# A change to a kernel

A Trainium2 kernel in raw Bass. Each change is traced through the code before it is run; then its result is given, and at the end why.

## The inputs

From the reference program:

~~~python
D_MODEL = 2048
BATCH = 1
SEQ = 256
DEPTH = 1
D_INNER_A = 3 * D_MODEL // 2
HEAD_DIM_A = 64
N_HEADS_A = D_INNER_A // HEAD_DIM_A
N_GROUPS_A = 8
HEADS_PER_GROUP = N_HEADS_A // N_GROUPS_A
D_STATE_A = 128
CONV_A = 4
CHUNK = 256
CONV_DIM_A = D_INNER_A + 2 * N_GROUPS_A * D_STATE_A
D_S5 = D_MODEL // 2
S5_GROUP = 16
N_GROUPS_S5 = D_S5 // S5_GROUP
S5_STATE = 64
D_FF = 256 * ((8 * D_MODEL // 3 + 255) // 256)
CONV_FFN = 3
EPS = 1e-6
DT_MIN = 1e-3
DT_MAX = 1e-1
EIG_MAX = -1e-4
IN_COLS = D_INNER_A + CONV_DIM_A + N_HEADS_A + D_S5 + 2 * D_MODEL
kernel_name = "hybrid_ssd_s5_gated_convffn"
~~~

The reference program's inputs, by name, type and shape:

~~~text
x: float32 [1, 256, 2048]
norm_mix_w: float32 [1, 2048]
w_in: float32 [1, 2048, 13360]
conv_a_w: float32 [1, 4, 5120]
conv_a_b: float32 [1, 5120]
dt_bias: float32 [1, 48]
a_log: float32 [1, 48]
d_a: float32 [1, 48]
norm_a_w: float32 [1, 3072]
w_proj_a: float32 [1, 3072, 2048]
s5_lam_re: float32 [1, 64, 64]
s5_lam_im: float32 [1, 64, 64]
s5_log_dt: float32 [1, 64]
s5_b_re: float32 [1, 64, 64, 16]
s5_b_im: float32 [1, 64, 64, 16]
s5_c_re: float32 [1, 64, 16, 64]
s5_c_im: float32 [1, 64, 16, 64]
s5_d: float32 [1, 1024]
w_s5_glu: float32 [1, 1024, 4096]
w_out: float32 [1, 2048, 2048]
norm_ffn_w: float32 [1, 2048]
w_up: float32 [1, 2048, 11264]
conv_ffn_w: float32 [1, 3, 11264]
conv_ffn_b: float32 [1, 11264]
w_down: float32 [1, 5632, 2048]
norm_final_w: float32 [2048]
~~~

## The kernel

This version passes the check below. Parts that the changes do not touch are left out, as marked.

~~~python
import math
from contextlib import ExitStack
import numpy as np
import concourse.bass as bass
from concourse import mybir
F32, F32R, I32 = mybir.dt.float32, mybir.dt.float32r, mybir.dt.int32
ALU, ACTF = mybir.AluOpType, mybir.ActivationFunctionType
ds = bass.ds
P = 128
L = 256
D_MODEL, D_INNER, D_S5, D_FF = 2048, 3072, 1024, 5632
HEADS, GROUPS = 48, 8
HPG = HEADS // GROUPS
# ... lines 14 to 16 left out
EPS, EIG_MAX = 1e-6, -1e-4
KT = D_MODEL // P
S5T = 32
RING = 4
UNIT = 4 * 256
# ... lines 22 to 29 stand in the diff
    N_UNITS += _g * _q
    if _n in TOKEN_MAJOR:
        N_CHUNKS += _g // 2
    elif _n in MIXED:
# ... lines 34 to 37 left out
PARM = {}
_at = 0
for _n, _w in (("norm_mix", 16), ("norm_ffn", 16), ("norm_final", 16), ("norm_a", 24), ("d_a", 24),
               ("conv_a_w", 160), ("conv_a_b", 40), ("conv_f_w", 264), ("conv_f_b", 88), ("s5_d", 8)):
# ... lines 42 to 48 stand in the diff
TWO_PI = 6.2831850
class Tally:
    def __init__(self, eng, sem):
        self.eng, self.sem, self.n, self.i, self.per, self.start = eng, sem, 0, None, 0, 0
    def enter(self, i, per, first=0):
        self.i, self.per, self.first, self.start = i, per, first, self.n
    def leave(self, turns):
        assert self.n - self.start == self.per, f"{self.n - self.start} steps in a turn, not {self.per}"
        self.i, self.n = None, self.start + (turns - self.first) * self.per
    def begun(self, ins):
        ins.then_inc(self.sem, 1)
        self.n += 1
    def hold(self, but=0):
        n = self.n - but
        self.eng.wait_ge(self.sem, n if self.i is None else self.i * self.per + (n - self.first * self.per))
# ... lines 64 to 66 left out
def build_program(nc, a, out):
    ctx = ExitStack()
    with ctx:
        base = nc.sbuf_base + -nc.sbuf_base % 64
        room = nc.sbuf_usable_end - base
        K = 1024
        def at(name, shape, dt, off):
            size = 4 * math.prod(shape[1:])
            assert off + size <= room, (name, off, size, room)
            return nc.alloc_sbuf_tensor_at(name, shape, dt, offset=base + off)
        raw = at("raw", [P, RING, UNIT], F32, 0)
        whi = at("whi", [P, RING, UNIT], F32R, 16 * K)
        wlo = at("wlo", [P, RING, UNIT], F32R, 32 * K)
# ... lines 80 to 82 left out
        vn = at("vn", [P, KT, L], F32, 80 * K)
        nw = at("nw", [P, KT, 2 * L], F32R, 80 * K)
        ff = at("ff", [P, 60, 2 * L], F32R, 48 * K)
# ... lines 86 to 134 left out
        C = W + 21 * K
# ... lines 136 to 138 left out
        tsum = at("tsum", [P, 2, L], F32, C + 2048)
# ... lines 140 to 147 left out
        def comes_late(name, i, r):
            return name == "bc" and i == 1 and r in (2, 3)
        parm = at("parm", [P, N_PARM], F32, C + 6208)
        rs = at("rs", [P, L], F32, C + 8832)
# ... lines 152 to 157 stand in the diff
        dtp = at("dtp", [P, 3], F32, C + 10624)
        scr = nc.dram_tensor("decay_rows", (HEADS, ML), F32).ap()
        merged_at = nc.dram_tensor("merged_blocks", (2, 4, 32, 4, 128), F32).ap()
        tokens_at = nc.dram_tensor("token_blocks", (2, 4, 32, 4, 192), F32).ap()
        blocks_at = nc.dram_tensor("up_blocks", (4, 32, 4, 256), F32).ap()
        psum = ctx.enter_context(nc.psum_tensor("psum", [P, 8, 512], F32))
        BU = [psum[:, 4 + r, :].rearrange("p (k n) -> p k n", k=2) for r in range(4)]
        YS5, YS5_LAST = psum[:, 2, 0:L], psum[:, 5, 0:L]
        CB = psum[:, 6, 0:ML]
# ... lines 167 to 174 stand in the diff
        x_in, w_in = [[sem(f"{n}{k}") for k in range(4)] for n in ("x_in", "w_in")]
        parm_in, s5_in, h_in, out_done, scr_w = map(sem, ("parm_in", "s5_in", "h_in", "out_done", "scr_w"))
        dec_in = [sem("dec_in0"), sem("dec_in1")]
        hi_ready, lo_ready, unit_used, hsum_ready, sum_ready = map(
            sem, ("hi_ready", "lo_ready", "unit_used", "hsum_ready", "sum_ready"))
        dve_step, act_step, pool_step, const_ready = map(sem, ("dve_step", "act_step", "pool_step", "const_ready"))
        c_in, parm_rest, b0_in, b_in = map(sem, ("c_in", "parm_rest", "b0_in", "b_in"))
        xsq_sum, xwhi_ready, xwlo_ready, hw_ready, hwhi_ready, hwlo_ready = map(
            sem, ("xsq_sum", "xwhi_ready", "xwlo_ready", "hw_ready", "hwhi_ready", "hwlo_ready"))
        xsq_ready, sq_ready, sqacc_ready, ns_ready, rs_ready, v_ready, vhi_ready, vlo_ready = map(
            sem, ("xsq_ready", "sq_ready", "sqacc_ready", "ns_ready", "rs_ready", "v_ready", "vhi_ready", "vlo_ready"))
        dtp_in, dt_in, dt_exp, dt_row, dt_inv = map(
            sem, ("dtp_in", "dt_in", "dt_exp", "dt_row", "dt_inv"))
        wdt_in, wdt_ready, dts_ready, dt_half, dt_sum, dt_scaled = map(
            sem, ("wdt_in", "wdt_ready", "dts_ready", "dt_half", "dt_sum", "dt_scaled"))
        s5_square, s5_inv, s5p_ready, u_ready, iota_ready, angm_ready = map(
            sem, ("s5_square", "s5_inv", "s5p_ready", "u_ready", "iota_ready", "angm_ready"))
        ubs_ready, rot_free, bu_used, modulus_ready, state_ready, state_in = map(
            sem, ("ubs_ready", "rot_free", "bu_used", "modulus_ready", "state_ready", "state_in"))
        th_ready, sincos, bu_ready, ang_ready, tab_ready, x5_ready, y5_ready, cz_ready, y5_out, y5_gelu, y5_hi, y5_lo = map(
            sem, ("th_ready", "sincos", "bu_ready", "ang_ready", "tab_ready", "x5_ready", "y5_ready", "cz_ready",
                  "y5_out", "y5_gelu", "y5_hi", "y5_lo"))
        tap_ready = sem("tap_ready")
        z_done, conv_done, xbc_done, cb_ready, scan_ready, exp_ready, m_ready, y_ready = map(
            sem, ("z_done", "conv_done", "xbc_done", "cb_ready", "scan_ready", "exp_ready",
                  "m_ready", "y_ready"))
# ... lines 201 to 207 stand in the diff
            sem, ("ysum_ready", "yz_ready", "ysq_ready", "yns_ready", "yrs_ready", "yv_ready", "yhi_ready", "ylo_ready"))
        ga_sig, gb_sig, glu_sig, m_sum, m_hi, m_lo, conv2_done, silu2_done, f_sum, f_hi, f_lo = map(
            sem, ("ga_sig", "gb_sig", "glu_sig", "m_sum", "m_hi", "m_lo", "conv2_done", "silu2_done", "f_sum",
                  "f_hi", "f_lo"))
        up_free, up_turned, cpad4_ready = map(sem, ("up_free", "up_turned", "cpad4_ready"))
        up_written, up_read = map(sem, ("up_written", "up_read"))
        out_free, out_turned, out_added, down_free, down_turned, down_added = map(
            sem, ("out_free", "out_turned", "out_added", "down_free", "down_turned", "down_added"))
        gate_free, proj_free, glu_free, m_turned, m_written, m_read = map(
            sem, ("gate_free", "proj_free", "glu_free", "m_turned", "m_written", "m_read"))
        block = ctx.enter_context(nc.Block())
        def col(name, n):
            return parm[:, ds(n + PARM[name], 1)]
        def group_bank(g):
            if GROUP0["out"] <= g < GROUP0["down"]:
                return 2 + 2 * (g - GROUP0["out"])
            return 2 * (g % 2)
        def sums(g, half):
            b = group_bank(g)
            return psum[:, b:b + 2, half * L:half * L + L]
        def chunk_banks(name, c):
            b = 2 * ((CHUNK0[name] + c) % 2)
            return psum[:, b:b + 2, :]
# ... lines 231 to 234 left out
        def _(sp):
# ... lines 236 to 255 left out
            def up_write(c):
                sp.wait_ge(up_free, c + 1)
                for q in range(4):
                    sp.dma_start(blocks_at[:, :, q, :].rearrange("j p x -> p j x"),
                                 flat[32 * q:32 * q + 32, :, :, :, :].rearrange("p j s t b -> p j (s t b)")
                                 ).then_inc(up_written, 16)
            def up_fetch(c):
                sp.wait_ge(up_written, c * 64 + 64)
                sp.dma_start(quad[:, :, :, :, :].rearrange("p q s t b -> p (q s t b)"),
                             blocks_at.rearrange("j p q x -> (j p) (q x)")).then_inc(up_read, 16)
# ... lines 266 to 290 left out
            for name in list(PHASES)[1:]:
                groups, quads, per = PHASES[name]
                if name == "zx":
                    sp.dma_start(parm[:, KT:], a["parm"][:, KT:]).then_inc(parm_rest, 16)
                    sp.dma_start(craw[:, :, :, :], a["s5_c"]).then_inc(c_in, 16)
                if name == "bc":
                    for j in range(groups * quads):
                        n = UNIT0[name] + j
                        sp.wait_ge(lo_ready, n - RING + 1)
                        sp.dma_start(raw[:, n % RING, :], a["w_bc"][j]).then_inc(w_in[n % RING], 16)
                    continue
                if name == "up":
                    w = a["w_up"].rearrange("(c g q) p (h n) -> c q h p g n", g=2, q=quads, h=2)
                    def up_units(i):
                        for j in range(4 * quads):
                            n, c, q, half = UNIT0[name] + j, j // (2 * quads), j % (2 * quads) // 2, j % 2
                            sp.wait_ge(lo_ready, i * (4 * quads) + (n - RING + 1))
# ... lines 308 to 310 left out
                            if not (isinstance(i, int) and i == 0):
                                if j % 8 == 2:
                                    up_write(i * 2 + (c - 2))
                                if j % 8 == 3:
                                    up_fetch(i * 2 + (c - 2))
                    up_units(0)
                    up_units(1)
                    with sp.Fori(2, groups // 4) as i:
                        up_units(i)
                    continue
                if name in TOKEN_MAJOR:
                    w = a["w_" + name].rearrange("(c g q) p (h n) -> c q h p g n", g=2, q=quads, h=2)
                    for j in range(groups * quads):
                        n, c, q, half = UNIT0[name] + j, j // (2 * quads), j % (2 * quads) // 2, j % 2
                        sp.wait_ge(lo_ready, n - RING + 1)
# ... lines 326 to 331 stand in the diff
                            if j in (6, 11):
                                first_tokens_fetch(j // 11)
                    continue
                if name in MIXED:
                    w = a["w_" + name].rearrange("(c g q) p (h n) -> c q h p g n", g=2, q=quads, h=2)
                    for j in range(groups * quads):
                        n, c, q, half = UNIT0[name] + j, j // (2 * quads), j % (2 * quads) // 2, j % 2
                        sp.wait_ge(lo_ready, n - RING + 1)
                        if c < 3:
                            sp.dma_start(raw[:, n % RING, :].rearrange("p (g n) -> p g n", g=2), w[c, q, half]
                                         ).then_inc(w_in[n % RING], 16)
# ... lines 343 to 352 stand in the diff
                        n = UNIT0[name] + j
                        sp.wait_ge(lo_ready, i * (per * quads) + (n - RING + 1))
                        at_j = 4 + j if name == "u" else j
# ... lines 356 to 358 left out
                        if name == "u" and 2 <= j < 10:
                            if j == 2:
                                sp.wait_ge(const_ready, 3)
                            r, g = (j - 2) // 2, j % 2
# ... lines 363 to 372 stand in the diff
            G = nc.gpsimd
            nc.gpsimd.memset(ones[:, :], 1.0).then_inc(const_ready, 1)
            nc.gpsimd.memset(dtp[:, :], 0.0).then_inc(const_ready, 1)
            nc.gpsimd.memset(bz[:, :, :], 0.0).then_inc(const_ready, 1)
            def load_b(blk):
                for r in range(4):
                    for g in range(2):
                        row = 32 * r + 16 * g
                        pool.dma_start(bz[row:row + 16, :, 64 * g:64 * g + 64],
                                       a["s5_b"][ds(blk * 8 + (2 * r + g), 1), :, :, :]
                                       .rearrange("o c k n -> (o c) k n")).then_inc(b_in, 16)
            def load_decay(g, half):
                rows = scr[ds(g * HPG + half * HALF, HALF), :]
                pool.dma_start(dec[half][:, :, :], rows.rearrange("(o h) n -> o h n", o=1).to_broadcast([P, HALF, ML])
                               ).then_inc(dec_in[half], 16)
# ... lines 388 to 406 left out
            def mul(to, x, y, op=ALU.mult):
                step.done(G.tensor_tensor(to, x, y, op))
# ... lines 409 to 555 left out
            pool.wait_ge(unit_used, UNIT0["out"])
# ... lines 557 to 559 left out
            pool.wait_ge(unit_used, UNIT0["out"] + 4)
            step.done(nc.gpsimd.memset(ident_end[:, :], 0.0))
            nc.gpsimd.affine_select(out=ident_end[:, :], in_=ident_end[:, :], compare_op=ALU.not_equal, fill=1.0,
                                    base=0, pattern=[[-1, P]], channel_multiplier=1).then_inc(ident_ready, 1)
            for n in range(2):
                pool.wait_ge(ns_ready, n + 1)
                if n == 0:
                    pool.wait_ge(glu_free, 8)
# ... lines 568 to 583 stand in the diff
            fn = nc.scalar.activation
            def split_hi(n, ahead=0):
                s = n % RING
                act.wait_ge(w_in[s], ahead * (16 // RING) + 16 * (n // RING + 1))
                if n >= RING:
                    act.wait_ge(unit_used, ahead + (n - RING + 1))
                fn(whi[:, s, :], raw[:, s, :], ACTF.Copy).then_inc(hi_ready, 1)
            def take_hsum(g, end, gi=0, ui=0):
                act.wait_ge(unit_used, ui + end)
                if g:
                    act.wait_ge(sum_ready, gi + g)
                fn(hsum[:, :, :], sums(g, 1), ACTF.Copy).then_inc(hsum_ready, 1)
            def root(count, to, nth, ns=NS):
                fn(rs[:, :], ns, ACTF.Ln, bias=EPS, scale=1.0 / count).then_inc(ns_free, 1)
                act.wait_ge(ns_free, nth)
                fn(rs[:, :], rs[:, :], ACTF.Exp, scale=-0.5).then_inc(to, 1)
# ... lines 600 to 602 left out
            def squares(c):
                act.wait_ge(x_in[c], 16)
                fn(xsq[:, c], xin[:, 4 * c:4 * c + 4, :], ACTF.Square).then_inc(xsq_ready, 1)
            def weighed_hi(k):
                fn(nw[:, k, 0:L], xin[:, k, :], ACTF.Identity, scale=col("norm_mix", k)).then_inc(xwhi_ready, 1)
            act.dma_start(parm[:, 0:KT], a["parm"][:, 0:KT]).then_inc(parm_in, 16)
# ... lines 609 to 611 left out
            for c in range(4):
                act.wait_ge(x_in[c], 16)
                for half, done in ((0, half_hi), (1, hi_ready)):
# ... lines 615 to 618 left out
                    fn(whi[:, c, w], raw[:, c, w], ACTF.Copy).then_inc(done, 1)
# ... lines 620 to 624 left out
            def group_hsum(name, i, r):
                _, per, quads, u0, g0 = phase(name)
                take_hsum(g0 + r, u0 + (r + 1) * quads, i * per, i * (per * quads))
            def normed_hi(c):
                act.wait_ge(v_ready, c + 1)
                fn(act16[:, 4 * c:4 * c + 4, 0:L], xin[:, 4 * c:4 * c + 4, :], ACTF.Copy).then_inc(vhi_ready, 1)
# ... lines 631 to 637 left out
            for r in range(1, 4):
                for j in range(4):
# ... lines 640 to 645 left out
                    if r == 2 and j == 3:
                        act.wait_ge(th_ready, 1)
                        fn(s5p[:, 9, :], s5k[:, 0, :], ACTF.Sin, scale=TWO_PI).then_inc(sincos, 1)
                        fn(s5p[:, 10, :], s5k[:, 0, :], ACTF.Sin, scale=TWO_PI / 2).then_inc(sincos, 1)
# ... lines 650 to 660 left out
            def sines(k, count):
# ... lines 662 to 666 left out
                fn(tab[k][:, 0:2, :], ang[:, 1:2, :].to_broadcast([P, 2, L]), ACTF.Sin, scale=-TWO_PI,
                   bias=TWO_PI / 4).then_inc(tab_ready, 1)
            def group_tap(name, i, r):
                _, per, quads, u0, g0 = phase(name)
# ... lines 671 to 676 left out
                for t in range(2):
# ... lines 678 to 681 left out
                    ins = fn(to.rearrange("p o n -> p (o n)"), cpad[:, t, 3:3 + L], ACTF.Identity,
                             scale=col("conv_a_w", q * 4 + 3), bias=col("conv_a_b", q))
                ins.then_inc(tap_ready, 1)
            def group_silu(name, i, r):
                _, per, quads, u0, g0 = phase(name)
# ... lines 687 to 701 left out
            def late_tap(g):
                act.wait_ge(sum_ready, phase("bc")[4] + g + 1)
                for t in range(2):
                    ins = fn(bc_of(g, t), bc[:, g, t, :], ACTF.Identity,
                             scale=col("conv_a_w", (24 + 2 * g + t) * 4 + 3), bias=col("conv_a_b", 24 + 2 * g + t))
# ... lines 707 to 711 left out
            def mixer_turn(name, i, blk, prev):
                _, per, quads, u0, g0 = phase(name)
                start = prev[0] == "u"
                for r in range(per):
# ... lines 716 to 718 left out
                    last = name == "bc" and i == 1 and r == per - 1
# ... lines 720 to 750 left out
            def gate_turn(i, prev, last=False):
# ... lines 752 to 757 left out
                def tokens(g, k):
                    act.wait_ge(x_read if g > 1 else first_read, 16 * (g - 1) if g > 1 else 16 * g + 16)
                    for hd in range(HPG):
                        a = hd % 2 * 2
                        ins = fn(xtok[:, k, 64 * hd:64 * hd + 64].rearrange("p (a i) -> p a i", a=2),
                                 xraw[g][:, a:a + 2, k, hd // 2, :], ACTF.Identity,
                                 scale=dtt[:, k, g * HPG + hd:g * HPG + hd + 1])
# ... lines 765 to 867 left out
            def squares_of(pair, nth):
                act.wait_ge(sqacc_ready, nth)
                fn(sq[:, :, :], h[:, 2 * pair:2 * pair + 2, :], ACTF.Square).then_inc(sq_ready, 1)
            def out_tail(s):
# ... lines 872 to 875 left out
                if s in after:
# ... lines 877 to 879 left out
                    else:
                        act.wait_ge(sum_ready, GROUP0["out"] + (pair - 5))
# ... lines 882 to 895 left out
            def take_blocks(c, cc):
                act.wait_ge(unit_used, c * 8 + (UNIT0["up"] + 8))
# ... lines 898 to 906 left out
            def ff_hi(c, skip):
                act.wait_ge(f_sum, c + 1)
                fn(ff[:, ds(c * 2 + skip, 2), 0:L], fsum[:, :, 0, :], ACTF.Copy).then_inc(f_hi, 1)
# ... lines 910 to 937 left out
            def up_end(j):
                if j < 8:
                    up_step(j, N_UP - 1, 1, N_UP - 2, KT)
                else:
                    up_step(j - 8, None, 0, N_UP - 1, KT)
            for s in range(88):
                if s < 88 - RING:
                    split_hi(UNIT0["down"] + s + RING)
# ... lines 946 to 948 left out
                if c >= 0 and j < 7:
                    parts = (0, 3, 6, 8, 10, 12, 14, 16)
                    if c and j == 0:
                        act.wait_ge(down_turned, c)
                    quadrants(quad_down, "down", c, parts[j], parts[j + 1], down_free)
# ... lines 954 to 975 stand in the diff
            V = nc.vector
            def split_lo(n, ahead=0):
                s = n % RING
                dve.wait_ge(hi_ready, ahead + (n + 1))
                V.tensor_tensor(wlo[:, s, :], raw[:, s, :], whi[:, s, :], ALU.subtract).then_inc(lo_ready, 1)
            def add_halves(to, g, gi=0):
                dve.wait_ge(hsum_ready, gi + (g + 1))
                V.tensor_tensor(to, sums(g, 0), hsum[:, :, :], ALU.add).then_inc(sum_ready, 1)
            def wide_rs(n):
                return rs[:, :].rearrange("p (o n) -> p o n", o=1).to_broadcast([P, n, L])
# ... lines 986 to 989 left out
            def mul(to, x, y, op=ALU.mult):
                step.done(V.tensor_tensor(to, x, y, op))
# ... lines 992 to 996 left out
            for c in range(4):
                for half, ready, done in ((0, half_hi, half_lo), (1, hi_ready, lo_ready)):
# ... lines 999 to 1002 left out
                    V.tensor_tensor(wlo[:, c, w], raw[:, c, w], whi[:, c, w], ALU.subtract).then_inc(done, 1)
            dve.wait_ge(wdt_in, 64)
            V.tensor_tensor(wdt[:, :, :], wdt[:, :, :], parm[:, 0:KT].rearrange("p (k o) -> p k o", o=1)
                            .to_broadcast([P, KT, 64]), ALU.mult).then_inc(wdt_ready, 1)
# ... lines 1007 to 1029 left out
            def dt_inverse():
                dve.wait_ge(dt_exp, 2)
                step.done(V.tensor_scalar(dtd[0:DT, :], dte[0:DT, :], 2.0, None, ALU.add))
                V.reciprocal(dtd[0:DT, :], dtd[0:DT, :]).then_inc(dt_inv, 1)
            def normed(c):
# ... lines 1035 to 1037 left out
                ins.then_inc(v_ready, 1)
# ... lines 1039 to 1046 left out
            def u_scaled(r):
                dve.wait_ge(sum_ready, u_group(r) + 1)
# ... lines 1049 to 1128 left out
            def conv_pair(to, tile, taps, w, b, ready, tap_done=False, frm=cpad, only=None):
                for k in only or range(taps - (2 if tap_done else 1), -1, -1):
                    off = 3 - (taps - 1) + k
# ... lines 1132 to 1147 left out
            def group_sums(name, i, r):
                _, per, quads, u0, g0 = phase(name)
# ... lines 1150 to 1157 left out
            def group_conv(name, i, r):
                _, per, quads, u0, g0 = phase(name)
# ... lines 1160 to 1204 left out
            def mixer_turn(name, i, blk, prev):
                _, per, quads, u0, g0 = phase(name)
                start = prev[0] == "u"
                for r in range(per):
# ... lines 1209 to 1211 left out
                    last = name == "bc" and i == 1 and r == per - 1
# ... lines 1213 to 1340 left out
            def proj_turn(c):
# ... lines 1342 to 1352 left out
                dve.wait_ge(unit_used, u0 + 12)
                dve.wait_ge(ga_sig, c + 1)
                V.tensor_tensor(gates[:, c, :, :], chunk_banks("proj", c), gates[:, c, :, :], ALU.mult
                                ).then_inc(proj_free, 1)
            for c in range(4):
                proj_turn(c)
            def merge(c):
                val_gate = chunk_banks("glu", c).rearrange("p t (g v n) -> p t g v n", g=2, v=2)
                dve.wait_ge(glu_sig, c + 1)
                V.tensor_tensor(hsum[:, :, :].rearrange("p t (g n) -> p t g n", g=2), val_gate[:, :, :, 0, :],
                                tsum[:, :, :].rearrange("p t (g n) -> p t g n", g=2), ALU.mult).then_inc(glu_free, 1)
# ... lines 1364 to 1395 left out
            def weigh_h(g):
# ... lines 1397 to 1400 left out
                else:
                    dve.wait_ge(sum_ready, GROUP0["out"] + (g - 5))
                for t in range(2):
                    ins = V.tensor_scalar(hw[:, t, :], h[:, ds(g * 2 + t, 1), :].rearrange("p o n -> p (o n)"),
# ... lines 1405 to 1433 stand in the diff
                    dve.wait_ge(added, c)
                V.transpose(to[:, :, :], quad[:, :, :, :, :].rearrange("p s t q b -> p s (t q b)")
                            ).then_inc(turned, 1)
# ... lines 1437 to 1441 left out
            def residual(name, r):
                g = GROUP0[name] + (r - 6)
                hg = h[:, 2 * r:2 * r + 2, :]
                dve.wait_ge(hsum_ready, g + 1)
                mul(hg, hg, hsum[:, :, :], ALU.add)
                V.tensor_tensor(hg, sums(g, 0), hg, ALU.add).then_inc(sum_ready, 1)
# ... lines 1448 to 1525 left out
            def up_end(j):
                if j < 8:
                    up_step(j, N_UP - 1, N_UP - 2, KT)
                else:
                    up_step(j - 8, None, N_UP - 1, KT)
            for s in range(88):
                if s < 88 - RING:
                    split_lo(UNIT0["down"] + s + RING)
                if s < 16:
                    up_end(s)
                c, j = s // 22 - 1, s % 22
                if c >= 0 and j == 7:
                    turn_chunk(c, quad_down, turned_down, down_free, down_turned, down_added)
                    add_chunk(c, turned_down, down_turned, down_added)
# ... lines 1540 to 1558 stand in the diff
            def unit(name, r, q, act, i=0):
                groups, quads, per = PHASES[name]
                n, g = UNIT0[name] + r * quads + q, GROUP0[name] + (r - 6 if name in MIXED else r)
                if name != "u0":
                    pe.wait_ge(lo_ready, i * (per * quads) + (n + 1))
# ... lines 1564 to 1571 stand in the diff
                for k in range(4):
                    row = 4 * q + k
# ... lines 1574 to 1580 stand in the diff
                        return slice(k * L + t * P, k * L + t * P + P)
                    for t in tiles:
                        mm(psum[:, b + t, :], whi[:, s, cols(t)], x, start=first, stop=False)
# ... lines 1584 to 1589 stand in the diff
                if j == 0 and name == "up":
                    if isinstance(i, int):
                        if c == 0:
                            pe.wait_ge(sum_ready, GROUP0["out"] + 1)
                        else:
                            pe.wait_ge(out_free, 3)
                    else:
                        pe.wait_ge(up_free, i * 2 + (c - 1))
                elif j == 0 and name == "down":
                    if c < 2:
                        pe.wait_ge(up_free, N_UP - 1 + c)
                    else:
                        pe.wait_ge(down_free, c - 1)
                elif j == 0 and name == "out" and c == 2:
                    pe.wait_ge(out_free, 1)
                elif j == 0:
                    at_c = CHUNK0[name] + c
                    if at_c < 2:
                        pe.wait_ge(sum_ready, GROUP0["gate"] - 1 + at_c)
# ... lines 1609 to 1626 stand in the diff
                return ins
            pe.wait_ge(const_ready, 1)
            for k in range(17):
                mm(WARM, ones[:, :], ones[:, :], start=True, stop=True)
            for q in range(4):
                unit("u0", 0, q, nw)
            pe.wait_ge(wdt_ready, 1)
            for k in range(KT):
                ins = mm(DTS[64 * (k % 2):64 * (k % 2) + 64], wdt[:, k, :], xin[:, k, :], start=k < 2, stop=k >= KT - 2)
            ins.then_inc(dts_ready, 1)
            unit("u", 0, 0, nw)
# ... lines 1638 to 1664 left out
            def mixer_turn(name, i, blk, prev):
                for r in range(4):
                    for q in range(4):
# ... lines 1668 to 1672 left out
                        if r == 0 and q == (0 if prev is None else 1):
                            s5_drive(blk, prev is None)
                            if prev is not None:
                                pe.wait_ge(sum_ready, prev * 4 + (GROUP0["zx"] + 4))
# ... lines 1677 to 1682 left out
            def group_squares(g):
                pe.wait_ge(ysum_ready, g + 1)
                if g:
                    pe.wait_ge(ns_free, g + 1)
# ... lines 1687 to 1689 left out
            def gate_turn(i, prev):
                def heads(half):
                    pe.wait_ge(m_ready, i * 2 + (half + 1))
# ... lines 1693 to 1701 left out
                def cb(g):
# ... lines 1703 to 1705 left out
                    mm(CB[:, L:ML], b[:, P:L], c[:, P:L], start=True, stop=True).then_inc(cb_ready, 1)
# ... lines 1707 to 1724 left out
                if prev is not None:
                    for j in range(6 if i == 1 else 5, 8):
                        unit_tokens("gate", i, j, act16)
            for i in range(GROUPS):
                gate_turn(i, i - 1 if i else None)
            for c in range(4):
                for j in range(12):
                    if c == 0:
                        pe.wait_ge(ylo_ready, (2 * j + 1) // TPG + 1)
                    unit_tokens("proj", c, j, y_hl)
                    if c == 0 and j == 0:
                        group_squares(GROUPS - 1)
            pe.wait_ge(y5_lo, 1)
# ... lines 1738 to 1768 stand in the diff
                        pe.wait_ge(m_lo, j + 1)
                    unit_tokens("out", c, j, act16)
            for r in (6, 7):
                for q in range(4):
                    unit("out", r, q, act16)
            for c in range(2):
                for j in range(8):
                    if c == 0:
                        pe.wait_ge(hwlo_ready, j + 1)
                    unit_tokens("up", c, j, nw)
                    if c == 0 and j == 7:
                        pe.wait_ge(sqacc_ready, 9)
                        ones_sum([sqacc[:, k, :] for k in range(2)]).then_inc(ns_ready, 1)
            with pe.Fori(1, N_UP // 2) as i:
                for c in range(2):
                    for j in range(8):
                        unit_tokens("up", c, j, nw, i)
            for c in range(3):
                for j in range(22):
# ... lines 1788 to 1811 stand in the diff
    w = w.reshape(rows // 512, 4, P, cols // 256, 256).transpose(3, 0, 2, 1, 4)
    return np.ascontiguousarray(w).reshape(-1, P, UNIT)
def _pairs(x, y, width=P):
    lead = x.shape[:-1]
# ... lines 1816 to 1821 left out
def kernel(**inputs):
# ... lines 1823 to 1827 left out
    z, x, b, c, dt, u, gate = (w_in[:, cut[k]:cut[k + 1]] for k in range(7))
    glu, up = v["w_s5_glu"][0], v["w_up"][0]
# ... lines 1830 to 1861 left out
~~~

## The check

Each version is built for the chip and then run in the instruction-level simulator with its race detector on. The run must end, and the outputs must be finite and agree with the reference within bounds. A version can fail by a data race, a semaphore race, a deadlock, NaN or inf, wrong values, a read of memory that it has not written, or a refusal by the build. The simulator fills memory that was never written with NaN and refuses most reads of bytes that still belong to an earlier tile.

## Change 1, to the kernel above

~~~diff
--- before.py
+++ after.py
@@ -22,8 +22,8 @@
 ML = L + P
 PHASES = {"u0": (1, 4, 1), "u": (3, 4, 3), "zx": (24, 4, 4), "bc": (8, 4, 4), "gate": (16, 4, 2),
           "proj": (8, 6, 2), "glu": (16, 2, 2), "out": (8, 4, 2), "up": (44, 4, 2), "down": (8, 11, 4)}
-TOKEN_MAJOR = ("gate", "proj", "glu", "up")
-MIXED = ("out", "down")
+TOKEN_MAJOR = ("gate", "proj", "glu", "up", "down")
+MIXED = ("out",)
 UNIT0, GROUP0, CHUNK0, N_UNITS, N_ALL, N_CHUNKS = {}, {}, {}, 0, 0, 0
 for _n, (_g, _q, _b) in PHASES.items():
     UNIT0[_n], GROUP0[_n], CHUNK0[_n] = N_UNITS, N_ALL, N_CHUNKS
@@ -42,7 +42,8 @@
     PARM[_n] = _at
     _at += _w
 N_PARM = _at
-PIECES = [(0, 1), (1, 2)] + [(k, k + 2) for k in range(2, KT, 2)]
+PIECES = [(0, 4), (4, 8), (8, 12)]
+LAST_UNITS = 4
 N_UP = PHASES["up"][0] // 2
 LOG2E, LN2_HI, LN2_LO = 1.4426950408889634, 0.693359375, -2.12194440054690583e-4
 MAGIC = 12582912.0
@@ -152,6 +153,11 @@
         sq = at("sq", [P, 2, L], F32, 185 * K)
         sqacc = at("sqacc", [P, 2, L], F32, 187 * K)
         rcol = at("rcol", [P, 2, 1], F32, 184 * K)
+        partial = at("partial", [P, 2, 1], F32, 192 * K)
+        total = at("total", [P, 2, 1], F32, 192 * K + 32)
+        diag = at("diag", [P, 2, P], F32, 189 * K)
+        squared = at("squared", [P, 2, 4 * P], F32, 96 * K)
+        h_tok = at("h_tok", [P, 2, 4 * P], F32, 193 * K - 64)
         ident_end = at("ident_end", [P, P], F32, 184 * K + 64)
         ones = at("ones", [P, P], F32, C + 9856)
         s5k = at("s5k", [P, 2, S5T], F32, C + 10368)
@@ -167,8 +173,8 @@
         YY = [psum[:, 7, 0:L], psum[:, 7, L:2 * L], psum[:, 4, 0:L]]
         NS, GROUP_NS, WARM = psum[:, 7, 0:L], psum[:, 5, 0:L], psum[:, 6, 0:P]
         DTS = psum[:, 4, 0:L]
-        SUM_T, ROOT_T = psum[:, 4:6, 0:1], psum[:, 6, 0:L]
-        LAST = psum[:, 7, 0:L]
+        SUM_T, ROW = psum[:, 4, 0:2].rearrange("p (t o) -> p t o", o=1), [psum[:, b, 0:P] for b in (5, 4)]
+        TURNED = [psum[:, 6 + t, :].rearrange("p (k n) -> p k n", k=4) for t in range(2)]
         DTT = psum[:, 4:7:2, ML:ML + HEADS]
         def sem(name):
             return ctx.enter_context(nc.semaphore(name))
@@ -201,7 +207,9 @@
         half_hi, half_lo = sem("half_hi"), sem("half_lo")
         x_blocks, x_written, x_read, first_written, first_read, xtok_ready, dtt_ready = map(
             sem, ("x_blocks", "x_written", "x_read", "first_written", "first_read", "xtok_ready", "dtt_ready"))
-        ns_free, late_sum, late_h = map(sem, ("ns_free", "late_sum", "late_h"))
+        ns_free, end_sum, h_tok_ready, partial_ready, total_ready = map(
+            sem, ("ns_free", "end_sum", "h_tok_ready", "partial_ready", "total_ready"))
+        diag_ready, turned_ready, v_last = map(sem, ("diag_ready", "turned_ready", "v_last"))
         ident_ready, sum_t_ready, root_ready, inv_ready, row_ready = map(
             sem, ("ident_ready", "sum_t_ready", "root_ready", "inv_ready", "row_ready"))
         ysum_ready, yz_ready, ysq_ready, yns_ready, yrs_ready, yv_ready, yhi_ready, ylo_ready = map(
@@ -326,6 +334,10 @@
                         sp.dma_start(raw[:, n % RING, :].rearrange("p (g n) -> p g n", g=2), w[c, q, half]
                                      ).then_inc(w_in[n % RING], 16)
                         merged_moves(n)
+                        if name == "down" and j in (2, 10):
+                            up_write(N_UP - 2 + j // 8)
+                        if name == "down" and j in (3, 11):
+                            up_fetch(N_UP - 2 + j // 8)
                         if name == "gate":
                             if j in (3, 9):
                                 first_tokens_write(j // 9)
@@ -343,10 +355,6 @@
                         else:
                             sp.dma_start(raw[:, n % RING, :], a["w_" + name][j]).then_inc(w_in[n % RING], 16)
                         merged_moves(n)
-                        if name == "down" and j in (2, 10):
-                            up_write(N_UP - 2 + j // 8)
-                        if name == "down" and j in (3, 11):
-                            up_fetch(N_UP - 2 + j // 8)
                     continue
                 with sp.Fori(0, groups // per) as i:
                     for j in range(per * quads):
@@ -363,10 +371,11 @@
                             row = 32 * r + 16 * g
                             sp.dma_start(bz[row:row + 16, :, 64 * g:64 * g + 64],
                                          a["s5_b"][2 * r + g]).then_inc(b0_in, 16)
-            for c, (k0, k1) in list(enumerate(PIECES))[::2]:
-                sp.wait_ge(v_ready, 4 + c + 1)
-                sp.dma_start(out[:, k0:k1, :], vn[:, k0:k1, :]).then_inc(out_done, 16)
-            sp.wait_ge(out_done, 16 * len(PIECES))
+            for t in range(2):
+                for c, (k0, k1) in enumerate(PIECES):
+                    sp.wait_ge(v_ready, 4 + 3 * t + c + 1)
+                    sp.dma_start(out[:, k0:k1, t * P:t * P + P], vn[:, k0:k1, t * P:t * P + P]).then_inc(out_done, 16)
+            sp.wait_ge(out_done, 128)
         @block.gpsimd
         def _(pool):
             step = Tally(pool, pool_step)
@@ -568,16 +577,13 @@
                 else:
                     pool.wait_ge(up_turned, N_UP)
                 nc.gpsimd.memset(sqacc[:, :, :], 0.0).then_inc(sqacc_ready, 1)
-                with pool.Fori(0, 8 - n) as i:
+                with pool.Fori(0, 8 - 2 * n) as i:
                     pool.wait_ge(sqacc_ready, i + (9 * n + 1))
                     pool.wait_ge(sq_ready, i + (8 * n + 1))
                     nc.gpsimd.tensor_tensor(sqacc[:, :, :], sqacc[:, :, :], sq[:, :, :],
                                             ALU.add).then_inc(sqacc_ready, 1)
-            pool.wait_ge(sqacc_ready, 17)
+            pool.wait_ge(sqacc_ready, 16)
             nc.gpsimd.tensor_tensor(sqacc[:, 0, :], sqacc[:, 0, :], sqacc[:, 1, :], ALU.add).then_inc(sqacc_ready, 1)
-            pool.wait_ge(sqacc_ready, 18)
-            pool.wait_ge(sq_ready, 16)
-            nc.gpsimd.tensor_tensor(sqacc[:, 0, :], sqacc[:, 0, :], sq[:, 0, :], ALU.add).then_inc(sqacc_ready, 1)
         @block.scalar
         def _(act):
             step = Tally(act, act_step)
@@ -954,22 +960,24 @@
                 if c >= 0 and j in (9, 10):
                     act.wait_ge(down_added, c + 1)
                     squares_of(2 * c + j - 9, 9 + 2 * c + j - 8)
-                if s == 76:
-                    take_hsum(GROUP0["down"], UNIT0["down"] + 77)
-                    act.wait_ge(sum_ready, GROUP0["down"] + 1)
-                    squares_of(6, 16)
-            act.wait_ge(sqacc_ready, 17)
-            for n, (t, at_t) in enumerate(((0, slice(0, L)), (1, slice(0, P)), (1, slice(P, L)))):
-                act.wait_ge(late_h, n + 1)
-                fn(sq[:, t, at_t], h[:, KT - 2 + t, at_t], ACTF.Square).then_inc(sq_ready, 1)
-                if t == 0:
-                    fn(tsum[:, 0, 0:1], ones[:, 0:1], ACTF.Sqrt)
-            act.wait_ge(sum_t_ready, 1)
-            fn(rcol[:, :, :], SUM_T, ACTF.Sqrt, bias=EPS, scale=1.0 / D_MODEL).then_inc(root_ready, 1)
-            for c, (k0, k1) in list(enumerate(PIECES))[1::2]:
-                act.wait_ge(v_ready, 4 + c + 1)
-                act.dma_start(out[:, k0:k1, :], vn[:, k0:k1, :]).then_inc(out_done, 16)
-            act.wait_ge(out_done, 16 * len(PIECES))
+            act.wait_ge(partial_ready, 1)
+            fn(tsum[:, 0, 0:1], ones[:, 0:1], ACTF.Sqrt)
+            for t in range(2):
+                act.wait_ge(end_sum, t + 1)
+                fn(squared[:, t, :], chunk_banks("down", 3)[:, t, :], ACTF.Square, accum_out=total[:, t, :]
+                   ).then_inc(total_ready, 1)
+                act.wait_ge(total_ready, t + 1)
+                fn(rcol[:, t, :], total[:, t, :], ACTF.Sqrt, bias=partial[:, t, :], scale=1.0 / D_MODEL
+                   ).then_inc(root_ready, 1)
+                fn(h_tok[:, t, :], chunk_banks("down", 3)[:, t, :], ACTF.Copy).then_inc(h_tok_ready, 1)
+                act.wait_ge(turned_ready, t + 1)
+                for k in range(4):
+                    ins = fn(vn[:, KT - 4 + k, t * P:t * P + P], TURNED[t][:, k, :], ACTF.Identity,
+                             scale=col("norm_final", KT - 4 + k))
+                ins.then_inc(v_last, 1)
+                act.wait_ge(v_last, t + 1)
+                act.dma_start(out[:, KT - 4:KT, t * P:t * P + P], vn[:, KT - 4:KT, t * P:t * P + P]).then_inc(out_done, 16)
+            act.wait_ge(out_done, 128)
         @block.vector
         def _(dve):
             step = Tally(dve, dve_step)
@@ -1405,29 +1413,13 @@
                                           col("norm_ffn", g * 2 + t), None, ALU.mult)
                 ins.then_inc(hw_ready, 1)
             def weigh_out(g):
-                if g < 6:
-                    dve.wait_ge(down_added, g // 2 + 1)
-                else:
-                    dve.wait_ge(sum_ready, GROUP0["down"] + (g - 5))
+                dve.wait_ge(down_added, g // 2 + 1)
                 for k in (2 * g, 2 * g + 1):
                     step.begun(V.tensor_scalar(vn[:, k, :], h[:, k, :], col("norm_final", k), None, ALU.mult))
             def weighed_h_lo(g):
                 dve.wait_ge(hwhi_ready, g + 1)
                 to = nw[:, ds(g * 2, 2), :]
                 V.tensor_tensor(to[:, :, L:2 * L], hw[:, :, :], to[:, :, 0:L], ALU.subtract).then_inc(hwlo_ready, 1)
-            def late_adds(t):
-                g, k = GROUP0["down"] + 1, KT - 2 + t
-                dve.wait_ge(late_sum, t + 1)
-                mul(h[:, k, :], sums(g, 0)[:, t, :], h[:, k, :], ALU.add)
-                if t == 0:
-                    V.tensor_tensor(h[:, k, :], sums(g, 1)[:, t, :], h[:, k, :], ALU.add).then_inc(late_h, 1)
-                else:
-                    mul(h[:, k, :], sums(g, 1)[:, t, :], h[:, k, :], ALU.add)
-                    dve.wait_ge(late_sum, 3)
-                    for half in (slice(0, P), slice(P, L)):
-                        V.tensor_tensor(h[:, k, half], LAST[:, half], h[:, k, half], ALU.add).then_inc(late_h, 1)
-                dve.wait_ge(late_h, 2 * t + 1)
-                step.begun(V.tensor_scalar(vn[:, k, :], h[:, k, :], col("norm_final", k), None, ALU.mult))
             def turn_chunk(c, quad, to, free, turned, added):
                 dve.wait_ge(free, c + 1)
                 if c:
@@ -1540,19 +1532,20 @@
                 if c >= 0 and j == 8:
                     weigh_out(2 * c)
                     weigh_out(2 * c + 1)
-                if s == 76:
-                    residual("down", 6)
-                if s == 77:
-                    weigh_out(6)
-            late_adds(0)
-            late_adds(1)
-            dve.wait_ge(root_ready, 1)
-            V.reciprocal(rcol[:, :, :], rcol[:, :, :]).then_inc(inv_ready, 1)
+            dve.wait_ge(sum_t_ready, 1)
+            V.tensor_scalar(partial[:, :, :], SUM_T, 1.0 / D_MODEL, EPS, ALU.mult, ALU.add).then_inc(partial_ready, 1)
             step.hold()
-            dve.wait_ge(row_ready, 1)
-            for k0, k1 in PIECES:
-                row = ROOT_T.rearrange("p (o n) -> p o n", o=1).to_broadcast([P, k1 - k0, L])
-                V.tensor_tensor(vn[:, k0:k1, :], vn[:, k0:k1, :], row, ALU.mult).then_inc(v_ready, 1)
+            for t in range(2):
+                half = slice(t * P, t * P + P)
+                dve.wait_ge(root_ready, t + 1)
+                V.reciprocal(rcol[:, t, :], rcol[:, t, :]).then_inc(inv_ready, 1)
+                dve.wait_ge(inv_ready, t + 1)
+                dve.wait_ge(ident_ready, 1)
+                V.tensor_scalar(diag[:, t, :], ident_end[:, :], rcol[:, t, :], None, ALU.mult).then_inc(diag_ready, 1)
+                dve.wait_ge(row_ready, t + 1)
+                for k0, k1 in PIECES:
+                    row = ROW[t].rearrange("p (o n) -> p o n", o=1).to_broadcast([P, k1 - k0, P])
+                    V.tensor_tensor(vn[:, k0:k1, half], vn[:, k0:k1, half], row, ALU.mult).then_inc(v_ready, 1)
         @block.tensor
         def _(pe):
             mm = nc.tensor.matmul
@@ -1564,8 +1557,6 @@
                 if q == 0 and name == "out":
                     if r == 6:
                         pe.wait_ge(out_free, 2)
-                elif q == 0 and name == "down":
-                    pe.wait_ge(down_free, r - 4)
                 elif q == 0 and g + (i * per if isinstance(i, int) else 0) >= 2:
                     pe.wait_ge(sum_ready, i * per + (g - 1))
                 s, b = n % RING, group_bank(g)
@@ -1574,7 +1565,7 @@
                     if name == "u0":
                         pe.wait_ge(xwlo_ready, row + 1)
                         pe.wait_ge(half_lo if k < 2 else lo_ready, n + 1)
-                    x = act[:, row + (KT if name == "down" and row >= KT else 0), :]
+                    x = act[:, row, :]
                     first, last = q == 0 and k == 0, q == quads - 1 and k == 3
                     tiles = range(2)
                     def cols(t):
@@ -1584,6 +1575,19 @@
                     for t in tiles:
                         ins = mm(psum[:, b + t, L:2 * L], wlo[:, s, cols(t)], x[:, 0:L], start=False, stop=last)
                 ins.then_inc(unit_used, 1)
+            def token_products(name, c, j, act, tokens, first, last):
+                n = UNIT0[name] + c * (2 * PHASES[name][1]) + j
+                banks = chunk_banks(name, c)
+                high, low = (w[:, n % RING, :].rearrange("p (g k n) -> p k g n", g=2, k=2) for w in (whi, wlo))
+                for k in range(2):
+                    row = 2 * j + k
+                    row += KT if name == "down" and row >= KT else 0
+                    for t in tokens:
+                        x_hi, x_lo = (act[:, row, off + t * P:off + t * P + P] for off in (0, L))
+                        mm(banks[:, t, :], x_hi, high[:, k], start=first and k == 0, stop=False)
+                        mm(banks[:, t, :], x_hi, low[:, k], start=False, stop=False)
+                        ins = mm(banks[:, t, :], x_lo, high[:, k], start=False, stop=last and k == 1)
+                return ins
             def unit_tokens(name, c, j, act, i=0):
                 n = UNIT0[name] + c * (2 * PHASES[name][1]) + j
                 pe.wait_ge(lo_ready, i * 16 + (n + 1))
@@ -1609,18 +1613,8 @@
                     for before, free in (("gate", gate_free), ("proj", proj_free), ("glu", glu_free)):
                         if CHUNK0[before] <= at_c - 2 < CHUNK0[before] + PHASES[before][0] // 2:
                             pe.wait_ge(free, at_c - 2 - CHUNK0[before] + 1)
-                banks = chunk_banks(name, c)
-                last = j == 2 * PHASES[name][1] - 1
-                high, low = (w[:, n % RING, :].rearrange("p (g k n) -> p k g n", g=2, k=2) for w in (whi, wlo))
-                for k in range(2):
-                    row = 2 * j + k
-                    row += KT if name == "down" and row >= KT else 0
-                    for t in range(2):
-                        x_hi, x_lo = (act[:, row, off + t * P:off + t * P + P] for off in (0, L))
-                        mm(banks[:, t, :], x_hi, high[:, k], start=j == 0 and k == 0, stop=False)
-                        mm(banks[:, t, :], x_hi, low[:, k], start=False, stop=False)
-                        ins = mm(banks[:, t, :], x_lo, high[:, k], start=False, stop=last and k == 1)
-                ins.then_inc(unit_used, 1)
+                token_products(name, c, j, act, range(2), j == 0, j == 2 * PHASES[name][1] - 1
+                               ).then_inc(unit_used, 1)
             def ones_sum(parts, ns=NS):
                 for k, x in enumerate(parts):
                     ins = mm(ns, ones[:, :], x, start=k == 0, stop=k == len(parts) - 1)
@@ -1738,31 +1732,6 @@
             for c in range(8):
                 for j in range(4):
                     unit_tokens("glu", c, j, yb_hl)
-            def late_tile(t):
-                _, quads, per = PHASES["down"]
-                b = group_bank(GROUP0["down"] + 1) + t
-                for q in (quads - 2, quads - 1):
-                    n = UNIT0["down"] + (2 * per - 1) * quads + q
-                    s = n % RING
-                    if t == 0:
-                        pe.wait_ge(lo_ready, n + 1)
-                    for k in range(4):
-                        x, w = ff[:, 4 * q + k + KT, :], slice(k * L + t * P, k * L + t * P + P)
-                        end = q == quads - 1 and k == 3
-                        if t == 0:
-                            mm(psum[:, b, :], whi[:, s, w], x, start=False, stop=False)
-                        else:
-                            mm(psum[:, b, L:2 * L], whi[:, s, w], x[:, L:2 * L], start=False, stop=False)
-                        ins = mm(psum[:, b, L:2 * L], wlo[:, s, w], x[:, 0:L], start=False, stop=end)
-                ins.then_inc(late_sum, 1)
-                if t == 1:
-                    for q in (quads - 2, quads - 1):
-                        s = (UNIT0["down"] + (2 * per - 1) * quads + q) % RING
-                        for k in range(4):
-                            x, w = ff[:, 4 * q + k + KT, 0:L], slice(k * L + P, k * L + 2 * P)
-                            ins = mm(LAST, whi[:, s, w], x, start=q == quads - 2 and k == 0,
-                                     stop=q == quads - 1 and k == 3)
-                    ins.then_inc(late_sum, 1)
             for c in range(3):
                 for j in range(8):
                     if c == 0:
@@ -1788,24 +1757,38 @@
                     if c == 0:
                         pe.wait_ge(f_lo, j + 1)
                     unit_tokens("down", c, j, ff)
-            for r in (6, 7):
-                for q in range(11 if r == 6 else 9):
-                    unit("down", r, q, ff)
-            late_tile(0)
-            late_tile(1)
-            pe.wait_ge(sqacc_ready, 19)
+            pe.wait_ge(ident_ready, 1)
+            for j in range(22 - LAST_UNITS):
+                unit_tokens("down", 3, j, ff)
+                if j == 0:
+                    for t in range(2):
+                        for k in range(4):
+                            mm(chunk_banks("down", 3)[:, t, k * P:k * P + P], h[:, KT - 4 + k, t * P:t * P + P],
+                               ident_end[:, :], start=False, stop=False)
+            pe.wait_ge(sqacc_ready, 17)
             for t in range(2):
-                mm(SUM_T[:, t, :], sqacc[:, 0, t * P:t * P + P], ones[:, 0:1], start=True, stop=False)
-            for t in range(2):
-                pe.wait_ge(sq_ready, 17 + t)
-                ins = mm(SUM_T[:, t, :], sq[:, 1, t * P:t * P + P], ones[:, 0:1], start=False, stop=True)
+                ins = mm(SUM_T[:, t, :], sqacc[:, 0, t * P:t * P + P], ones[:, 0:1], start=True, stop=True)
             ins.then_inc(sum_t_ready, 1)
-            pe.wait_ge(ident_ready, 1)
-            pe.wait_ge(inv_ready, 1)
-            for t in range(2):
-                ins = nc.tensor.transpose(ROOT_T[:, t * P:t * P + P], rcol[:, t, :].to_broadcast([P, P]),
-                                          ident_end[:, :])
-            ins.then_inc(row_ready, 1)
+            def last_tokens(t, js):
+                for j in js:
+                    if t == 0:
+                        pe.wait_ge(lo_ready, UNIT0["down"] + 66 + j + 1)
+                    ins = token_products("down", 3, j, ff, (t,), False, j == 21)
+                if j == 21:
+                    ins.then_inc(end_sum, 1)
+            def scaled_back(t):
+                pe.wait_ge(inv_ready, t + 1)
+                nc.tensor.transpose(ROW[t], rcol[:, t, :].to_broadcast([P, P]), ident_end[:, :]).then_inc(row_ready, 1)
+                pe.wait_ge(diag_ready, t + 1)
+                pe.wait_ge(h_tok_ready, t + 1)
+                for k in range(4):
+                    ins = mm(TURNED[t][:, k, :], h_tok[:, t, k * P:k * P + P], diag[:, t, :], start=True, stop=True)
+                ins.then_inc(turned_ready, 1)
+            last_tokens(0, range(18, 22))
+            last_tokens(1, range(18, 20))
+            scaled_back(0)
+            last_tokens(1, range(20, 22))
+            scaled_back(1)
     return nc
 def _units(w):
     rows, cols = w.shape
~~~

### Trace

1. The diff in order.
 - `down` moves from MIXED to TOKEN_MAJOR. N_CHUNKS changes, and so does the weight layout.
 - PIECES becomes three pieces of four blocks; LAST_UNITS = 4.
 - New SBUF tiles: partial, total, diag, squared, h_tok.
 - PSUM views: SUM_T in bank 4, ROW in banks 5 and 4, TURNED in banks 6 and 7.
 - Semaphores: late_sum and late_h go; end_sum, h_tok_ready, partial_ready, total_ready, diag_ready, turned_ready and v_last come.
 - SP: up_write/up_fetch for `down` move to the token-major branch; the output DMAs are split by token half.
 - Pool: the second loop runs 6 trips and the tail add is cut.
 - ACT: new end with Square+accum, Sqrt, Copy and scaled Identity.
 - DVE: partial, reciprocal, diag, and 3 pieces per half.
 - PE: `token_products` factored out; chunk 3 of `down` is run by hand.

2. Which banks does chunk 3 of `down` use? Chunks in order: gate 16/2=8, proj 4, glu 8, up 22, down 4. `if _n in TOKEN_MAJOR: N_CHUNKS += _g // 2`. MIXED `out` adds an unseen amount; `c < 3` chunks suggest 3. Then CHUNK0: gate 0, proj 8, glu 12, out 20, up 23, down 45 if 3 are added. b = 2*((45+3)%2) = 0, so chunk 3 is in banks 0-1, chunk 2 in banks 2-3 and chunk 1 in banks 0-1. The new tail uses banks 4-7, so either parity leaves 0-3 for the chunks.

3. Does chunk 3 wait for its bank to be drained? `unit_tokens("down", 3, 0)` meets `name == "down"` and, with c=3, `pe.wait_ge(down_free, c - 1)`, that is 2. down_free is given by ACT's `quadrants(quad_down, "down", c, ..., down_free)` once per chunk, so 2 means chunks 0 and 1 are drained. Chunk 1 shares the banks. Closed.

4. Weight indices: the token branch on SP iterates j over groups*quads = 88 with c = j // 22, and unit n = UNIT0 + j. `last_tokens` waits `UNIT0["down"] + 66 + j + 1`, which agrees with 3*22 = 66. The host layout of w_down for chunk 3 must become token-major; the DMA takes `a["w_down"]` as `(c g q) p (h n)`, 4*2*11 = 88 units. `_units` produces [cols/256, rows/512, P, UNIT], so w_down is (8 x 11) units and the same view that served c<3 serves c=3. A kernel() line special to chunk 3 would be left out, but the old MIXED branch for c=3 used `a["w_" + name][j]` on the same array. Closed.

5. up_write and up_fetch at j in (2, 10), (3, 11): same values, after merged_moves(n), as before. In the new branch they precede the `gate` test, and `j` is the same loop index. Closed.

6. Starting flags. j=0 of chunk 3 sends `start=j == 0 and k == 0` for each t, on bank t with 512 columns: `high[:, k]` is (g n) = 2 x 256 = 512 columns? UNIT = 1024 = g2 k2 n256, so `high[:, k]` has 2 x 256 = 512 columns. The whole bank is written. The identity products add h in [t, k*128..] with start=False after j=0. Columns k*128 of chunk 3 are features 3*512 + k*128, blocks 12+k = KT-4+k. Lhs `h[:, KT-4+k, t*P..]` is [feature, token], out = lhsT.T @ I = [token, feature]. This agrees with the layout, and TURNED comes back the right way.

7. Operand dtypes. mm of h with ident_end: h is the residual, F32 as the earlier DVE adds suggest, and ident_end is F32. Both fp32, while others are F32R. `ones_sum` also uses F32 operands, and DTS mixes wdt with xin. An fp32 matmul into an accumulating bank is legal by this page set. `mm(TURNED, h_tok, diag)` is F32 with F32.

8. Is h in blocks 12-15 final when PE reads it? These were last written by residual("out", 6 and 7): r = 6 is blocks 12-13 and r = 7 is 14-15. PE passed waits on hwlo_ready up to 8 in the first chunk of `up`, which follow weigh_h(g) after sum_ready, after those adds. Nothing printed in `down` writes them now, since `residual("down", 6)` and `late_adds` are gone. Closed. Are squares of chunk 3 counted? Pool counts pairs 0-5 in the loop and ACT counts the rest.

9. Pool count. n=1: memset takes sqacc_ready to 10 (n=0 gave 1+8 = 9). Loop i 0..5 waits i+10 and sq_ready i+9, ending at 16. `wait_ge(sqacc_ready, 16)`, add to 17. PE waits 17. ACT's squares_of(2c+j-9, 9+2c+j-8): c=0 j=9 gives nth 10, c=2 j=10 gives 15. sq_ready rises 8 to 14; the last wait is 5+9 = 14. Closed. c reaches only 0, 1, 2 in `s // 22 - 1` for s<88. Closed.

10. Deadlock check on weights. down_added 3 needs chunk 2 turned at s = 66+7. split_hi(UNIT0+s+4) at s=73 needs unit_used for the unit four back, and chunk 3 units j 0..17 give unit_used. The last units: s reaches 83, loading unit 87, which needs unit_used ≥ UNIT0+84 = 3*22+18 units. PE's plain chunk-3 loop supplies j=0..17, so 66+18 = 84. Exactly enough; the last four units sit in the four ring slots. Closed. PE waiting sqacc_ready 17 comes after those 18, and needs squares of pairs 4 and 5 at s=75, 76. DVE and ACT at that point need units up to 79, which PE has consumed up to what is loaded. No cycle.

11. `ident_ready` is taken by PE before chunk 3 and made by Pool in `out`. Bytes: ident_end sits at 184K+64, 512 bytes, ending 184K+576. rcol at 184K takes 8. sq 185K-187K, sqacc 187K-189K, diag 189K-190K, partial 192K, total 192K+32, h_tok 193K-64 to 197K-64. Is total+8 below 193K-64? Yes. squared at 96K-100K lies in ff (48K to 48K+60*2*1K = 168K).

12. ff overlap. squared covers ff rows (96-48)/2 = 24 and 25, both t: 4096 bytes is two rows of 2 KiB. ACT writes squared[t=0] after end_sum 1, row 24, and squared[t=1], row 25, after end_sum 2. While PE runs `last_tokens(1, 18..21)`, rows are 2j+k = 36..43, plus KT when ≥ 16: 52..59. Row 24 has physical use by 2j+k = 8, j=4, already past. Both tokens of j=4 finished before the end_sum increment. Closed. vn spans 80K to 96K (16 x 1 KiB) and nw 80K to 112K; ff rows 16-31 cover 80K-112K, which is the skipped range from `+KT`: rows 16..31 are skipped. So vn and squared are in the gap and never ff. nw was read by `up`, finished before. Closed.

13. h_tok, partial, total, diag at 189K-197K: who else owns those bytes? W, C and the tiles in between are left out; parm and others lie at C = W+21K. quad/turned_down/hsum locations are unseen. A clash with tsum or parm would need W near 170K; ones at C+9856 is live at the end. Those lines do not print W. Space: room cannot be formed exactly; ~208 KiB usable exceeds 197 KiB.

14. Bank 4-7 prior use: SUM_T in bank 4 starts with t=0 in column 0, then t=1 in column 1, each `start=True, stop=True`; the second clears bits only, data stays. ROW[1] in bank 4 overwrites later: transpose waits inv_ready 2, which DVE raises after reading SUM_T (`partial`). ROW[0] in bank 5 is read by DVE while PE writes 6. TURNED[0] in bank 6, TURNED[1] in bank 7. Four start=True in one bank, disjoint columns, none accumulating. `down` chunks use 0-3; the ns sum in bank 7 was consumed much earlier. Closed.

15. Bank collisions in 0-1: end_sum 1 is incremented on the last t=0 matmul; then PE writes only bank 1 (t=1) while ACT reads bank 0. ACT reads bank 1 after end_sum 2. Closed. ACT `turned_ready` is waited before reading bank 6 or 7.

16. ACT in-order: t=0 waits turned_ready 1, which PE gives in `scaled_back(0)` after h_tok_ready 1, diag_ready 1 and inv_ready 1; root_ready 1 precedes these. PE then runs j 20-21 and end_sum 2. No cycle. `fn(rcol...)` reads total under total_ready and partial under partial_ready. `accum_out` writes total without prior memset; the accumulator output is written by the instruction. Sqrt of sum/D + partial (sum/D + EPS) is right. DVE reading `ident_end` and rcol waits inv_ready. Rcol[0] against later ACT rcol[1]: disjoint bytes.

17. DVE vn: `step.hold()` covers weigh_out's begun steps for blocks 0-11, v_ready 4 + 3t + c + 1 matches three increments per half over the earlier 4. out_done: 6 SP DMAs and 2 ACT = 8*16 = 128. Closed. ACT's vn blocks 12-15 are written by nobody else. tsum[0,0:1] dummy: the last earlier user under the name tsum is merge's DVE read, long ordered; other tiles on its bytes stand in lines left out.

18. Forecast: the riskiest new access is ACT's write of `squared` over the ff/nw region during PE's last units, and `row += KT if name == "down" and row >= KT else 0` closes it. The placement of partial, diag and h_tok rests on lines left out. No printed line shows a fault, so the likeliest end is a pass.

Verdict before the run: it passes the check (chance of passing: 75 in 100).

### Result

The version passed the check. It also gave the right result on a Trainium2 chip.

## Why change 1 passed

A near version failed with a data race:

~~~text
PsumBankConflict: PSUM bank conflict (core 0): Activation READ(psum) and the earlier DVE READ(psum) both use PSUM bank 0, partitions 0-31, and nothing orders them: the earlier instruction is DVE instruction #1665 and engine Activation is only synchronized with DVE instructions through #1664.
Prior Instruction I-7715 : DVE TensorCopy wait:S[end_sum]>=1 out=[dt.float32@h_tok_143_set:[[1024, 128], [1, 512]]] in=[dt.float32@psum_set:[[4096, 128], [1, 512]]]  update:S[h_tok_ready]++1
[cut]
~~~

From that version to this one:

~~~diff
--- before.py
+++ after.py
@@ -157,5 +157,5 @@
         total = at("total", [P, 2, 1], F32, 192 * K + 32)
         diag = at("diag", [P, 2, P], F32, 189 * K)
-        squared = at("squared", [P, 4 * P], F32, 190 * K)
+        squared = at("squared", [P, 2, 4 * P], F32, 96 * K)
         h_tok = at("h_tok", [P, 2, 4 * P], F32, 193 * K - 64)
         ident_end = at("ident_end", [P, P], F32, 184 * K + 64)
@@ -962,12 +962,13 @@
                     squares_of(2 * c + j - 9, 9 + 2 * c + j - 8)
             act.wait_ge(partial_ready, 1)
-            fn(squared[:, 0:1], ones[:, 0:1], ACTF.Sqrt)
+            fn(tsum[:, 0, 0:1], ones[:, 0:1], ACTF.Sqrt)
             for t in range(2):
                 act.wait_ge(end_sum, t + 1)
-                fn(squared[:, :], chunk_banks("down", 3)[:, t, :], ACTF.Square, accum_out=total[:, t, :]
+                fn(squared[:, t, :], chunk_banks("down", 3)[:, t, :], ACTF.Square, accum_out=total[:, t, :]
                    ).then_inc(total_ready, 1)
                 act.wait_ge(total_ready, t + 1)
                 fn(rcol[:, t, :], total[:, t, :], ACTF.Sqrt, bias=partial[:, t, :], scale=1.0 / D_MODEL
                    ).then_inc(root_ready, 1)
+                fn(h_tok[:, t, :], chunk_banks("down", 3)[:, t, :], ACTF.Copy).then_inc(h_tok_ready, 1)
                 act.wait_ge(turned_ready, t + 1)
                 for k in range(4):
@@ -1537,6 +1538,4 @@
             for t in range(2):
                 half = slice(t * P, t * P + P)
-                dve.wait_ge(end_sum, t + 1)
-                V.tensor_copy(h_tok[:, t, :], chunk_banks("down", 3)[:, t, :]).then_inc(h_tok_ready, 1)
                 dve.wait_ge(root_ready, t + 1)
                 V.reciprocal(rcol[:, t, :], rcol[:, t, :]).then_inc(inv_ready, 1)
~~~

The place most easily broken is the drain of the last `down` chunk. `chunk_banks("down", 3)[:, t, :]` is read twice: once for the sum of squares and once for the token copy `h_tok`. In the near version ACT's `ACTF.Square` and DVE's `V.tensor_copy(h_tok[:, t, :], ...)` both waited only for `end_sum` t + 1, so nothing ordered the two readers.

The message shows this for t = 0. DVE TensorCopy I-7715, with `wait:S[end_sum]>=1`, and an Activation read both use bank 0, partitions 0-31. ACT was synchronized with DVE only through #1664, and the copy is #1665. The Activation instruction is not printed; likely it is the Square.

In this version `fn(h_tok[:, t, :], chunk_banks("down", 3)[:, t, :], ACTF.Copy).then_inc(h_tok_ready, 1)` puts the copy on ACT, whose queue is strict FIFO, and the DVE copy is gone. No printed DVE line reads that chunk. DVE's tail reads `SUM_T` and `ROW`, in banks 4 and 5, while ACT also reads `TURNED` in 6 and 7.

The rule is in the message and in the Trainium skill's PSUM page: two engines on one bank and quadrant collide, reads against reads included.

The trace in hindsight. The forecast was right, but step 15 closed only PE against ACT on banks 0-1 and never asked whether DVE reads there; step 18 named another access as riskiest.

Step 4, "must become token-major": the diff changes no host line; chunk 3 takes the view of the same array that chunks 0 to 2 already took, as the step's end says.

Step 10, "need units up to 79": at s = 76 the split is of unit 80.

Step 12, "Row 24 has physical use by 2j+k = 8, j=4": row 8 stays physical row 8; rows 16 to 31 are skipped, so 24 and 25 are never read, as its end says.

Step 15, "PE writes only bank 1": `scaled_back(0)` can write `ROW[0]` in bank 5 while ACT copies bank 0. Harmless.

Step 2's count for `out` was a guess; the message's bank 0 agrees. Step 13 left the placement open, and steps 7 and 16 took the dtypes and the accumulator's write as given without a printed line; the pass and chip result settle them for this version.

To carry over. When a change makes two instructions read one PSUM bank and quadrant after the same semaphore, check whether they sit on different engines; reads alone collide, so let one engine do both or order them with a wait.
